# A change to a kernel

A Trainium2 kernel in Tile for eight cores. Each change is traced through the code before it is run; then its result is given, and at the end why.

## The inputs

From the reference program:

~~~python
D_MODEL = 1024
BATCH = 1
SEQ = 2048
DEPTH = 1
DEC_BATCH = 1
DEC_SEQ = 512
PAST_LEN = 128
N_MIXERS = 4
D_FF = 4 * D_MODEL
EPS = 1e-6
POOL_WINDOWS = (2, 4, 8, 16)
N_POOL_GROUPS = len(POOL_WINDOWS)
POOL_GROUP = D_MODEL // N_POOL_GROUPS
CONV_WIDTH = 31
SGU_WIDTH = D_MODEL
SGU_HEADS = 4
SGU_HEAD_DIM = SGU_WIDTH // SGU_HEADS
SGU_CHUNK = 128
FNET_GROUPS = 4
FNET_GROUP = D_MODEL // FNET_GROUPS
N_POOL_LAYERS = (DEPTH - 0 + N_MIXERS - 1) // N_MIXERS
N_CONV_LAYERS = (DEPTH - 1 + N_MIXERS - 1) // N_MIXERS
N_SGU_LAYERS = (DEPTH - 2 + N_MIXERS - 1) // N_MIXERS
N_FNET_LAYERS = (DEPTH - 3 + N_MIXERS - 1) // N_MIXERS
kernel_name = "interleaved_pool_conv_sgu_fourier_encoder"
_drawn_inputs = setup_float32
def setup_float32(seed: int = 0) -> dict:
    key = jax.random.key(0)
    ks = jax.random.split(key, 32)
    D = D_MODEL
    def nrm(k, shape, scale):
        return jax.random.normal(k, shape, jnp.float32) * scale
    def gain(k, shape):
        return 1.0 + 0.05 * jax.random.normal(k, shape, jnp.float32)
    return {
        "x_prompt": nrm(ks[0], (BATCH, SEQ, D), 1.0),
        "x_sample": nrm(ks[1], (DEC_BATCH, DEC_SEQ, D), 1.0),
        "norm_mix_g": gain(ks[2], (DEPTH, D)),
        "norm_mlp_g": gain(ks[3], (DEPTH, D)),
        "w_up": nrm(ks[4], (DEPTH, D, D_FF), D ** -0.5),
        "w_down": nrm(ks[5], (DEPTH, D_FF, D), D_FF ** -0.5),
        "final_norm_g": gain(ks[6], (D,)),
        "pool_w": nrm(ks[7], (N_POOL_LAYERS, N_POOL_GROUPS, POOL_GROUP, POOL_GROUP), POOL_GROUP ** -0.5),
        "pool_scale": gain(ks[8], (N_POOL_LAYERS, D)),
        "conv_w_in": nrm(ks[9], (N_CONV_LAYERS, D, 2 * D), D ** -0.5),
        "conv_b_in": nrm(ks[10], (N_CONV_LAYERS, 2 * D), 0.02),
        "conv_dw": nrm(ks[11], (N_CONV_LAYERS, CONV_WIDTH, D), CONV_WIDTH ** -0.5),
        "conv_dw_b": nrm(ks[12], (N_CONV_LAYERS, D), 0.02),
        "conv_ln_g": gain(ks[13], (N_CONV_LAYERS, D)),
        "conv_ln_b": nrm(ks[14], (N_CONV_LAYERS, D), 0.02),
        "conv_w_out": nrm(ks[15], (N_CONV_LAYERS, D, D), D ** -0.5),
        "conv_b_out": nrm(ks[16], (N_CONV_LAYERS, D), 0.02),
        "sgu_w_in": nrm(ks[17], (N_SGU_LAYERS, D, 2 * SGU_WIDTH), D ** -0.5),
        "sgu_b_in": nrm(ks[18], (N_SGU_LAYERS, 2 * SGU_WIDTH), 0.02),
        "sgu_ln_g": gain(ks[19], (N_SGU_LAYERS, SGU_WIDTH)),
        "sgu_ln_b": nrm(ks[20], (N_SGU_LAYERS, SGU_WIDTH), 0.02),
        "sgu_ws": nrm(ks[21], (N_SGU_LAYERS, SGU_HEADS, SGU_CHUNK, SGU_CHUNK), SGU_CHUNK ** -0.5),
        "sgu_bs": gain(ks[22], (N_SGU_LAYERS, SGU_HEADS, SGU_CHUNK)),
        "sgu_w_out": nrm(ks[23], (N_SGU_LAYERS, SGU_WIDTH, D), SGU_WIDTH ** -0.5),
        "sgu_b_out": nrm(ks[24], (N_SGU_LAYERS, D), 0.02),
        "fnet_w_out": nrm(ks[25], (N_FNET_LAYERS, D, D), D ** -0.5),
        "fnet_b_out": nrm(ks[26], (N_FNET_LAYERS, D), 0.02),
    }
def setup_float32(seed=0):
    import zlib
    import numpy as np
    out = dict(_drawn_inputs(seed))
    spreads = {}
    factors = {}
    for name, (base, spread) in spreads.items():
        noise = np.random.default_rng([zlib.crc32(name.encode()), seed]).standard_normal(out[name].shape)
        drawn = base * np.exp(spread * noise) if base else spread * noise
        out[name] = __import__('jax').numpy.asarray(drawn.astype(out[name].dtype))
    for name, factor in factors.items():
        out[name] = (out[name] * factor).astype(out[name].dtype)
    return out
def setup_inputs():
    return {k: jnp.asarray(v).astype(jnp.bfloat16) for k, v in setup_float32(0).items()}
~~~

## The kernel

This version passes the check below.

~~~python
from contextlib import ExitStack
import ml_dtypes
import numpy as np
import concourse.bass as bass
from concourse import mybir
from concourse.libnrt import PhysicalAddress, get_dma_mask_from_physical, physical_to_logical_core_id
D = 1024
F = 4096
S_P = 2048
S_S = 512
NP_ = 256
NS_ = 64
NT = NP_ + NS_
WINS = (2, 4, 8, 16)
EPS = 1e-6
KT = D // 128
FT = F // 128
DS = D // 2 + 1
ROWS = (128, 128, 112)
REACH = (((0, 136, 0),), ((120, 256, 0),), ((0, 8, 0), (248, 320, 8)))
WID = (136, 136, 80)
PITCH = (144, 144, 80)
BOFF = (0, 4 * PITCH[0], 4 * (PITCH[0] + PITCH[1]))
NBAND = 4 * sum(PITCH)
TOEP = 144
NSTAT = 4 * TOEP
NEND = 4 * WID[2] + NS_
def input_shard_spec():
    return {}
def _rank0_of(arm):
    first = arm.logical - arm.logical % 8
    for k in range(128):
        if physical_to_logical_core_id(k, arm.node_id_4) == first:
            return PhysicalAddress.from_phys(k, node_id=arm.node_id_4)
    raise AssertionError(first)
def _inside(g, t, lo, hi, win):
    a, b = np.maximum(t - win // 2, lo), np.minimum(t + win // 2, hi)
    return (g >= a) & (g < b), b - a
def _table():
    r, t = np.arange(128)[:, None], np.arange(TOEP)[None] - 8
    stat = [_inside(r, t, -999, 999, win)[0] / win - (r == t) for win in WINS]
    ends = np.zeros((8, ROWS[2], NEND), np.float32)
    for pid in range(8):
        own = 256 * pid
        rows_s = min(max(64 * pid - 8, 0), S_S - 80) + np.arange(80)[:, None]
        rows_p = np.concatenate([max(own - 8, 0) + np.arange(16), min(own + 248, S_P - 16) + np.arange(16)])[:, None]
        cols_s = 64 * pid + np.arange(64)[None]
        cols_p = own + np.concatenate([np.arange(8), 248 + np.arange(8)])[None]
        mine = (rows_p >= own) & (rows_p < own + 256)
        for w, win in enumerate(WINS):
            o = w * WID[2]
            full, cnt = _inside(rows_s, cols_s, 0, S_S, win)
            ends[pid, :80, o + 16:o + 80] = full / cnt - (rows_s == cols_s)
            full, cnt = _inside(rows_p, cols_p, 0, S_P, win)
            ends[pid, 80:, o:o + 16] = full / cnt - mine * _inside(rows_p, cols_p, -9999, 9999, win)[0] / win
        ends[pid, :80, 4 * WID[2]:] = rows_s == cols_s
    return np.concatenate(stat, 1).astype(ml_dtypes.bfloat16), ends.astype(ml_dtypes.bfloat16)
def kernel(tc, ins, outs):
    nc = tc.nc
    bf, f32 = mybir.dt.bfloat16, mybir.dt.float32
    AF, OP = mybir.ActivationFunctionType, mybir.AluOpType
    ENG = mybir.EngineType
    ts = bass.ts
    stat_np, ends_np = _table()
    stat_t = nc.inline_tensor(stat_np, name="band_table")
    ends_t = nc.inline_tensor(ends_np, name="ends_table")
    x_p, x_s = ins["x_prompt"][0], ins["x_sample"][0]
    w_up = ins["w_up"][0].rearrange("(k p) f -> p k f", p=128)
    w_dn = ins["w_down"][0].rearrange("(k p) d -> p k d", p=128)
    pool_w = ins["pool_w"][0].rearrange("g (c p) e -> p (g c) e", p=128)
    out_p, out_s = outs[0][0], outs[1][0]
    with ExitStack() as st:
        E = st.enter_context
        c = E(tc.sbuf_pool(name="c", bufs=1))
        wup_pool = E(tc.sbuf_pool(name="wup", bufs=5))
        wk = E(tc.sbuf_pool(name="wk", bufs=3))
        ps = E(tc.psum_pool(name="ps", bufs=8))
        pro = tc.sbuf_pool(name="pro", bufs=1)
        pr = pro.__enter__()
        def bank():
            return ps.tile([128, 512], f32, name="mm")
        pw = pr.tile([128, 8, 256], bf, name="pw")
        gv = pr.tile([24, 128], bf, name="gv")
        scb = pr.tile([128, D], bf, name="scb")
        xt = [pr.tile([128, D], bf, name=f"xt{r}") for r in range(3)]
        stat = c.tile([128, NSTAT], bf, name="stat")
        ends = pr.tile([ROWS[2], NEND], bf, name="ends")
        ident = c.tile([128, 128], bf, name="ident")
        nc.gpsimd.memset(ident[:], 0.0)
        nc.gpsimd.affine_select(out=ident[:], in_=ident[:], compare_op=OP.not_equal, fill=1.0, base=0, pattern=[[-1, 128]], channel_multiplier=1)
        ident = ident[:]
        for i, n in enumerate(("norm_mix_g", "norm_mlp_g")):
            nc.gpsimd.dma_start(out=gv[8 * i:8 * i + 8], in_=ins[n][0].rearrange("(k p) -> k p", p=128))
        nc.gpsimd.dma_start(out=gv[16:24], in_=ins["final_norm_g"].rearrange("(k p) -> k p", p=128))
        for arm in tc.SwitchCoreId([ENG.SP]):
            rank = arm.logical % 8
            own, s0 = 256 * rank, min(max(64 * rank - 8, 0), S_S - 80)
            before, after = max(own - 8, 0), min(own + 248, S_P - 16)
            nc.sync.dma_start(out=xt[0][:], in_=x_p[own:own + 128, :])
            nc.sync.dma_start(out=xt[1][:], in_=x_p[own + 128:own + 256, :])
            nc.sync.dma_start(out=xt[2][0:80], in_=x_s[s0:s0 + 80, :])
            nc.sync.dma_start(out=xt[2][80:96], in_=x_p[before:before + 16, :])
            nc.sync.dma_start(out=xt[2][96:112], in_=x_p[after:after + 16, :])
            nc.sync.dma_start(out=scb[0:32, 0:512], in_=ins["pool_scale"][0:1, 0:512].to_broadcast([32, 512]))
            nc.sync.dma_start(out=stat[:], in_=stat_t[:, :])
            nc.sync.dma_start(out=ends[:], in_=ends_t[rank])
        nc.sync.dma_start(out=pw[:, 0:4], in_=pool_w[:, 0:4])
        nc.sync.dma_start(out=scb[:, 512:D], in_=ins["pool_scale"][0:1, 512:D].to_broadcast([128, 512]))
        nc.sync.dma_start(out=pw[:, 4:8], in_=pool_w[:, 4:8])
        wub = []
        wdn = c.tile([128, FT, D], bf, name="wdn")
        def load_up(b):
            t = wup_pool.tile([128, KT, 512], bf, name="wub")
            for h in range(2 if b < 3 else 1):
                ks = slice(4 * h, 4 * h + 4) if b < 3 else slice(0, KT)
                nc.sync.dma_start(out=t[:, ks], in_=w_up[:, ks, ts(b, 512)])
            wub.append(t)
        for b in range(FT // 4):
            load_up(b)
        for h in range(2):
            for b in range(4):
                nc.sync.dma_start(out=wdn[:, ts(b, 8), ts(h, 512)], in_=w_dn[:, ts(b, 8), ts(h, 512)])
        g3b = c.tile([128, D], bf, name="g3b")
        nc.sync.dma_start(out=g3b[:], in_=ins["final_norm_g"].rearrange("(o d) -> o d", o=1).to_broadcast([128, D]))
        warm = c.tile([128, 512], bf, name="warm")
        nc.vector.memset(warm[:], 1.0)
        ones = warm[:, 0:128]
        epst = c.tile([128, 1], f32, name="epst")
        nc.vector.memset(epst[:], EPS)
        ssq = pr.tile([128, 6], f32, name="ssq")
        nc.vector.memset(ssq[:], 1.0)
        rest = pr.tile([128, 3], f32, name="rest")
        rms = pr.tile([128, 4], f32, name="rms")
        nc.scalar.activation(out=rms[:, 3:4], in_=epst[:], func=AF.Sqrt)
        gcol = c.tile([128, 24], f32, name="gcol")
        pws = pr.tile([128, 8, 256], bf, name="pws")
        diag = c.tile([128, KT, 128], bf, name="diag")
        junk = pr.tile([128, D], bf, name="junk")
        junk2 = [pr.tile([128, 640], bf, name=f"junk2_{r}") for r in range(3)]
        s1 = pr.tile([128, 3], f32, name="s1")
        band = pr.tile([128, NBAND], bf, name="band")
        dT = pr.tile([128, KT, NT], bf, name="dT")
        sq2 = pr.tile([128, KT, NT], bf, name="sq2")
        pad = [c.tile([128, 128], bf, name=f"pad{i}") for i in range(4)]
        x2g = c.tile([128, KT, NT], bf, name="x2g")
        x2r = c.tile([128, KT, NT], bf, name="x2r")
        a2T = c.tile([128, FT, NT], bf, name="a2T")
        xtok = [c.tile([128, KT, 128], bf, name=f"xtok{i}") for i in range(2)]
        s2b = c.tile([128, NT], f32, name="s2b")
        rms2 = c.tile([128, NT], f32, name="rms2")
        def dve_square(r, part, a, b):
            nc.vector.scalar_tensor_tensor(out=junk2[r][0:ROWS[r], 0:b - a], in0=xt[r][0:ROWS[r], a:b], scalar=1.0,
                                           in1=xt[r][0:ROWS[r], a:b], op0=OP.mult, op1=OP.mult,
                                           accum_out=ssq[0:ROWS[r], part:part + 1])
        def act_square(r, part, a, b):
            nc.scalar.activation(out=junk[0:ROWS[r], a:b], in_=xt[r][0:ROWS[r], a:b], func=AF.Square,
                                 accum_out=ssq[0:ROWS[r], part:part + 1])
        def invert(r):
            nc.vector.reciprocal(s1[0:ROWS[r], r:r + 1], rms[0:ROWS[r], r:r + 1])
        def scale_band(r, w0, w1):
            n = ROWS[r]
            to = band[0:n, BOFF[r] + w0 * PITCH[r]:BOFF[r] + w1 * PITCH[r]]
            if r < 2:
                to = to.rearrange("p (w c) -> p w c", w=w1 - w0)[:, :, 0:WID[r]]
                fr = stat[:, w0 * TOEP:w1 * TOEP].rearrange("p (w c) -> p w c", w=w1 - w0)[:, :, 8 - 8 * r:8 - 8 * r + WID[r]]
            else:
                fr = ends[:, w0 * WID[2]:w1 * WID[2]]
            nc.vector.tensor_scalar(out=to, in0=fr, scalar1=s1[0:n, r:r + 1], scalar2=None, op0=OP.mult)
        with tc.manual_schedule(engines={ENG.PE, ENG.DVE, ENG.Activation, ENG.Pool}):
            wp = bank()
            def spin(n):
                for i in range(n):
                    nc.tensor.matmul(wp[:], lhsT=ones, rhs=warm[:], start=True, stop=True)
            for p in range(32, 128, 32):
                nc.gpsimd.tensor_copy(scb[p:p + 32, 0:512], scb[0:32, 0:512])
            def scale_pool(eng, a, n, half=None):
                cols = slice(0, 256) if half is None else ts(half, 128)
                eng.tensor_tensor(
                    out=pws[:, a:a + n, cols].rearrange("p (g c) e -> p g c e", c=2),
                    in0=pw[:, a:a + n, cols].rearrange("p (g c) e -> p g c e", c=2),
                    in1=scb[:, 128 * a:128 * (a + n)].rearrange("p (g c e) -> p g c e", g=n // 2, c=1)[:, :, :, cols].to_broadcast([128, n // 2, 2, 256 if half is None else 128]),
                    op=OP.mult)
            px, pd = {}, {}
            def place(e, homes=None, rs=(0, 1, 2)):
                if e not in px:
                    px[e] = [(0, NT, home[e] if e < 2 else bank(), 0)] if homes is None else [(0, 192, homes[0], 320), (192, NT, homes[1], 320)]
                for r in rs:
                    a, b = ((0, 128), (128, 256), (256, 320))[r]
                    for lo, hi, t, at in px[e]:
                        l, h = max(lo, a), min(hi, b)
                        if l >= h:
                            continue
                        rhs = ident[:, l - a:h - a] if r < 2 else ends[0:80, 4 * WID[2]:]
                        n = ROWS[r] if r < 2 else 80
                        nc.tensor.matmul(t[:, at + l - lo:at + h - lo], lhsT=xt[r][0:n, ts(e, 128)], rhs=rhs,
                                         start=(l == lo and e != 4), stop=False, skip_group_check=True)
            pd[5] = wp
            for k in range(2, 5):
                pd[k] = bank()
            home = [bank(), bank()]
            early = ((0, None), (1, None), (2, (pd[2], pd[3])), (3, (pd[4], pd[5])), (4, home))
            pd[0], pd[1] = bank(), bank()
            spin(6)
            for r in range(2):
                if r:
                    spin(1)
                for e, homes in early:
                    place(e, homes, (r,))
            def root(r):
                n = ROWS[r]
                nc.scalar.activation(out=rms[0:n, r:r + 1], in_=ssq[0:n, 2 * r:2 * r + 1], func=AF.Sqrt, scale=1.0 / D, bias=rest[0:n, r:r + 1])
            def share(r):
                n = ROWS[r]
                nc.vector.tensor_scalar(out=rest[0:n, r:r + 1], in0=ssq[0:n, 2 * r + 1:2 * r + 2], scalar1=1.0 / D, scalar2=EPS, op0=OP.mult, op1=OP.add)
            act_square(0, 0, 0, 512)
            dve_square(0, 1, 512, D)
            share(0)
            act_square(1, 2, 0, 448)
            dve_square(1, 3, 448, D)
            root(0)
            act_square(2, 4, 0, 608)
            dve_square(2, 5, 608, D)
            share(1)
            share(2)
            gps = pd[0][:, NT:NT + 24]
            nc.tensor.matmul(gps, lhsT=gv[:], rhs=ident[0:24, 0:24], start=True, stop=True, skip_group_check=True)
            for e, homes in early:
                place(e, homes, (2,))
            root(1)
            root(2)
            nc.scalar.activation(out=gcol[:], in_=gps, func=AF.Copy)
            invert(0)
            scale_band(0, 0, 4)
            invert(1)
            invert(2)
            scale_band(1, 0, 1)
            scale_band(2, 0, 4)
            scale_band(1, 1, 4)
            scale_pool(nc.vector, 0, 2, 0)
            scale_pool(nc.gpsimd, 0, 2, 1)
            for h in range(2):
                scale_pool(nc.gpsimd, 2, 2, h)
            for g in range(2, 4):
                scale_pool(nc.gpsimd, 2 * g, 2)
            def pooled(k, r):
                for i, (a, b, o) in enumerate(REACH[r]):
                    o += BOFF[r] + (k // 2) * PITCH[r]
                    nc.tensor.matmul(pd[k][:, a:b], lhsT=xt[r][0:ROWS[r], ts(k, 128)], rhs=band[0:ROWS[r], o:o + b - a],
                                     start=(r == 0 and k not in (2, 3, 4, 5)), stop=(r == 2 and i == 1), skip_group_check=True)
            def drain_pooled(k):
                if k % 2:
                    nc.scalar.activation(out=dT[:, k], in_=pd[k][:, 0:NT], func=AF.Copy, scale=gcol[:, k:k + 1])
                else:
                    nc.vector.tensor_scalar(out=dT[:, k], in0=pd[k][:, 0:NT], scalar1=gcol[:, k:k + 1], scalar2=None, op0=OP.mult)
            def fold(b, a):
                nc.vector.tensor_tensor(out=sq2[:, a], in0=sq2[:, a], in1=sq2[:, b], op=OP.add)
            def mix(e):
                g = e // 2
                for cc in range(2):
                    for lo, hi, t, at in px[e]:
                        nc.tensor.matmul(t[:, at:at + hi - lo], lhsT=pws[:, 2 * g + cc, ts(e % 2, 128)], rhs=dT[:, 2 * g + cc, lo:hi],
                                         start=False, stop=(cc == 1), skip_group_check=True)
            def settle(e):
                for lo, hi, t, at in px[e]:
                    nc.scalar.activation(out=x2r[:, e, lo:hi], in_=t[:, at:at + hi - lo], func=AF.Copy)
                nc.vector.tensor_scalar(out=x2g[:, e], in0=x2r[:, e], scalar1=gcol[:, 8 + e:9 + e], scalar2=None, op0=OP.mult)
                if e % 2 or e == 6:
                    nc.vector.tensor_tensor(out=sq2[:, e], in0=x2r[:, e], in1=x2r[:, e], op=OP.mult)
                else:
                    nc.gpsimd.tensor_tensor(out=sq2[:, e], in0=x2r[:, e], in1=x2r[:, e], op=OP.mult)
            for k in range(6):
                pooled(k, 0)
            for ks in ((0, 1), (2, 3, 4, 5)):
                for r in (1, 2):
                    for k in ks:
                        pooled(k, r)
                        if r == 2:
                            drain_pooled(k)
            zz = []
            def up_k(ft, k):
                b = wub[ft // 4]
                nc.tensor.matmul(zz[ft][:, 0:NT], lhsT=b[:, k, ts(ft % 4, 128)], rhs=x2g[:, k], start=(k == 0), stop=(k == KT - 1))
            def more_pooled(k):
                pd[k] = bank()
                for r in range(3):
                    pooled(k, r)
                drain_pooled(k)
            mix(0)
            mix(1)
            more_pooled(6)
            settle(0)
            settle(1)
            mix(2)
            settle(2)
            more_pooled(7)
            mix(3)
            settle(3)
            zz.append(bank())
            zz.append(bank())
            for k in range(KT):
                for ft in range(2):
                    up_k(ft, k)
                for e in {1: (4,), 2: (5,), 3: (6, 7)}.get(k, ()):
                    if e > 4:
                        place(e)
                    mix(e)
                    settle(e)
            for j in range(4, KT):
                nc.gpsimd.tensor_scalar(out=diag[:, j], in0=ident, scalar1=gcol[:, 16 + j:17 + j], scalar2=None, op0=OP.mult)
            for t in pad:
                nc.gpsimd.memset(t[:], 0.0)
            def up_evac(ft):
                t = wk.tile([128, NT], bf, name="relu")
                nc.vector.scalar_tensor_tensor(out=t[:], in0=zz[ft][:, 0:NT], scalar=0.0, in1=s2b[:], op0=OP.max, op1=OP.mult)
                nc.scalar.activation(out=a2T[:, ft], in_=t[:], func=AF.Square)
            def up(ft):
                zz.append(bank())
                for k in range(KT):
                    up_k(ft, k)
            fold(7, 6)
            fold(5, 4)
            fold(6, 4)
            fold(3, 2)
            fold(1, 0)
            fold(2, 0)
            fold(4, 0)
            up(2)
            up(3)
            q = bank()
            nc.tensor.matmul(q[:, 0:NT], lhsT=ones, rhs=sq2[:, 0], start=True, stop=True)
            nc.scalar.activation(out=rms2[:], in_=q[:, 0:NT], func=AF.Sqrt, scale=1.0 / D, bias=epst[:])
            nc.vector.reciprocal(s2b[:], rms2[:])
            for ft in range(4):
                up_evac(ft)
            blocks = [(ci, bd, bt) for ci in range(2) for bd in range(4) for bt in range(4)]
            for ft in range(4, FT):
                up(ft)
                up_evac(ft)
                for ci, bd, bt in blocks[32 * (ft - 4) // (FT - 4):32 * (ft - 3) // (FT - 4)]:
                    t0 = 128 * ci + 32 * bt
                    nc.vector.transpose(out=xtok[ci][32 * bt:32 * bt + 32, :, 32 * bd:32 * bd + 32],
                                        in_=x2r[32 * bd:32 * bd + 32, :, t0:t0 + 32])
            pro.__exit__(None, None, None)
            rvp = E(tc.sbuf_pool(name="rvp", bufs=1, reuse_waits="tile"))
            near = [rvp.tile([128, 3, D], bf, name=f"near{i}") for i in range(2)]
            far = [rvp.tile([128, 4, D], bf, name=f"far{i}") for i in range(2)]
            near.append(rvp.tile([128, 2, DS], f32, name="near2"))
            far.append(rvp.tile([128, 2, DS], f32, name="far2"))
            os_near = rvp.tile([128, 2, D], bf, name="os_near")
            os_far = rvp.tile([128, 2, D], bf, name="os_far")
            ysend = rvp.tile([64, DS], f32, name="ysend")
            ysend_y = ysend[:].bitcast(bf)
            nc.gpsimd.memset(near[2][:], 0.0)
            nc.gpsimd.memset(far[2][:], 0.0)
            shared = [t[:] for t in near + far]
            cc = E(tc.collective(replica_groups=[list(range(8))], shared_outs=shared, sems=7))
            GROUPS = (((1, 2, 3, 4, 5, 6, 7),), ((1, 2), (3, 4, 5), (6, 7)), ((1, 2), (3, 4, 5), (6, 7)))
            FIRST = (0, 1, 4)
            def slot(ci, r):
                if ci < 2:
                    return near[ci][:, r - 1] if r < 4 else far[ci][:, r - 4]
                if r < 4:
                    return near[2][64:128, 0] if r == 3 else near[2][64 * (r - 1):64 * r, 1]
                return far[2][64 * (r % 2):64 * (r % 2) + 64, (r - 4) // 2]
            def send(ci, src, a, b, first=False, last=False):
                for arm in tc.SwitchCoreId([ENG.Pool]):
                    rank = arm.logical % 8
                    if rank == 0:
                        if first:
                            cc.wait_entry_barrier(synchronizes=shared)
                        if last:
                            for g, ranks in enumerate(GROUPS[ci]):
                                cc.wait_inc(cc.sems[FIRST[ci] + g], (3 if ci == 2 else 1) * sum(16 if r < 4 else 8 for r in ranks),
                                            acquire=[near[0][:], far[0][:]] if ci == 0 else [slot(ci, r) for r in ranks])
                        continue
                    to = _rank0_of(arm)
                    dst = slot(ci, rank)[:, a:b]
                    sem = cc.sems[FIRST[ci] + [g for g, ranks in enumerate(GROUPS[ci]) if rank in ranks][0]]
                    cc.remote_dma(dst, src[:, a:b], remote_sem=sem, pid=to.pnc, routing_id=to.rid,
                                  dma_engine_mask=get_dma_mask_from_physical(arm.pa.phys, to.phys))
            def store(*pairs):
                for arm in tc.SwitchCoreId([ENG.SP]):
                    if arm.logical % 8 == 0:
                        for to, fr in pairs:
                            nc.sync.dma_start(out=to, in_=fr)
            def gather(ci, yo):
                send(ci, yo, 0, D, first=(ci == 0), last=True)
                dst = out_p.rearrange("(r c p) d -> c p r d", c=2, p=128)[ci]
                if ci == 0:
                    store((dst[:, 0], yo[:]), (dst[:, 1:4], near[0][:]), (dst[:, 4:8], far[0][:]))
                else:
                    store((dst[:, 0], yo[:]), (dst[:, 1:3], near[1][:, 0:2]), (dst[:, 3], near[1][:, 2]),
                          (dst[:, 4:6], far[1][:, 0:2]), (dst[:, 6:8], far[1][:, 2:4]))
            def down(j, c0, n, mid):
                m = bank()
                fuse = c0 == 256 and j == KT - 1
                if fuse:
                    nc.tensor.matmul(m[:, 0:n], lhsT=ident, rhs=x2r[:, j, c0:c0 + n], start=True, stop=False)
                for f in range(FT):
                    nc.tensor.matmul(m[:, 0:n], lhsT=wdn[:, f, ts(j, 128)], rhs=a2T[:, f, c0:c0 + n],
                                     start=(f == 0 and not fuse), stop=(f == FT - 1))
                    if f == 20 and mid:
                        mid()
                u = wk.tile([128, 128], bf, name="u") if n == 128 else pad[j % 2]
                sq = pad[2] if fuse else wk.tile([128, 128], bf, name="sq")
                if fuse:
                    nc.scalar.activation(out=sq[:, 0:n], in_=m[:, 0:n], func=AF.Square)
                    nc.scalar.activation(out=u[:, 0:n], in_=m[:, 0:n], func=AF.Copy)
                else:
                    nc.vector.tensor_tensor(out=u[:, 0:n], in0=m[:, 0:n], in1=x2r[:, j, c0:c0 + n], op=OP.add)
                    nc.scalar.activation(out=sq[:, 0:n], in_=u[:, 0:n], func=AF.Square)
                return u, sq
            def add_up(j, sq, acc):
                if j == 0:
                    nc.gpsimd.tensor_copy(acc[0][:, 0:64], sq[:, 0:64])
                elif j < KT - 1:
                    nc.gpsimd.tensor_tensor(out=acc[j == KT - 2][:, 0:64], in0=acc[0][:, 0:64], in1=sq[:, 0:64], op=OP.add)
            def to_rows(j, ug, bds):
                to = ysend_y[:, 0:D].rearrange("p (k d) -> p k d", d=128)
                for bd in bds:
                    for bt in range(2):
                        nc.vector.transpose(out=to[32 * bt:32 * bt + 32, j - 1:j + 1, 32 * bd:32 * bd + 32],
                                            in_=ug[32 * bd:32 * bd + 32, :, 32 * bt:32 * bt + 32])
            def post(j, u, sq, y, ss, acc):
                if j == KT - 1:
                    nc.tensor.matmul(ss[:, 0:1], lhsT=acc[1][:], rhs=ones[:, 0:1], start=True, stop=False)
                    nc.tensor.matmul(ss[:, 0:1], lhsT=sq[:], rhs=ones[:, 0:1], start=False, stop=True)
                nc.tensor.matmul(y[:, ts(j - 4, 128)], lhsT=u[:], rhs=diag[:, j], start=True, stop=True)
            def root3(n, ss):
                r3 = wk.tile([128, 1], f32, name="r3")
                nc.scalar.activation(out=r3[0:n], in_=ss[0:n, 0:1], func=AF.Sqrt, scale=1.0 / D, bias=epst[0:n])
                return r3
            z = c.tile([128, D], bf, name="z")
            zg = c.tile([128, D], bf, name="zg")
            def down_rows(ci):
                yo = c.tile([128, D], bf, name=f"yo{ci}")
                ss = wk.tile([128, 4], f32, name="ss")
                xr = xtok[ci][:].rearrange("p k d -> p (k d)")
                for h in range(2):
                    m = bank()
                    hs = ts(h, 512)
                    for f in range(FT):
                        nc.tensor.matmul(m[:], lhsT=a2T[:, f, ts(ci, 128)], rhs=wdn[:, f, hs], start=(f == 0), stop=(f == FT - 1))
                    nc.vector.tensor_tensor(out=z[:, hs], in0=m[:], in1=xr[:, hs], op=OP.add)
                    nc.scalar.activation(out=yo[:, hs], in_=z[:, hs], func=AF.Square, accum_out=ss[:, h:h + 1])
                    eng = nc.vector if h else nc.gpsimd
                    eng.tensor_tensor(out=zg[:, hs], in0=z[:, hs], in1=g3b[:, hs], op=OP.mult)
                    if h == 0:
                        nc.vector.tensor_scalar(out=ss[:, 2:3], in0=ss[:, 0:1], scalar1=1.0 / D, scalar2=EPS, op0=OP.mult, op1=OP.add)
                r3 = wk.tile([128, 1], f32, name="r3")
                nc.scalar.activation(out=r3[:], in_=ss[:, 1:2], func=AF.Sqrt, scale=1.0 / D, bias=ss[:, 2:3])
                def rest():
                    s3 = wk.tile([128, 1], f32, name="s3")
                    nc.vector.reciprocal(s3[:], r3[:])
                    nc.scalar.activation(out=yo[:, 0:512], in_=zg[:, 0:512], func=AF.Copy, scale=s3[:])
                    nc.vector.tensor_scalar(out=yo[:, 512:1024], in0=zg[:, 512:1024], scalar1=s3[:], scalar2=None, op0=OP.mult)
                    gather(ci, yo)
                return rest
            def scale_rows(eng, to, fr, h=None):
                s3 = fr[:, D // 2:DS]
                fr = fr.bitcast(bf)[:, 0:D] if h is None else fr.bitcast(bf)[:, ts(h, 512)]
                if eng is nc.scalar:
                    eng.activation(out=to, in_=fr, func=AF.Copy, scale=s3)
                else:
                    eng.tensor_scalar(out=to, in0=fr, scalar1=s3, scalar2=None, op0=OP.mult)
            def sample_post(j, y, ss):
                if j == 5:
                    nc.scalar.activation(out=ysend_y[:, 512:768], in_=y[0:64, 0:256], func=AF.Copy)
                elif j == 6:
                    nc.scalar.activation(out=ysend_y[:, 768:896], in_=y[0:64, 256:384], func=AF.Copy)
                    send(2, ysend, 256, 448)
                elif j == 7:
                    r3 = root3(64, ss)
                    nc.vector.tensor_copy(ysend_y[:, 896:D], y[0:64, 384:512])
                    nc.vector.reciprocal(ysend[:, D // 2:DS], r3[0:64])
                    send(2, ysend, 448, DS, last=True)
                    dst = out_s.rearrange("(s q) d -> q s d", q=128)
                    scale_rows(nc.vector, os_near[0:64, 0], ysend[:])
                    for h in range(2):
                        scale_rows(nc.vector, os_near[:, 1, ts(h, 512)], near[2][:, 1], h)
                    scale_rows(nc.scalar, os_near[64:128, 0], near[2][64:128, 0])
                    for h in range(2):
                        scale_rows(nc.vector, os_far[:, h], far[2][:, h])
                    store((out_s[0:64], os_near[0:64, 0]), (out_s[64:192, 0:512], os_near[:, 1, 0:512]),
                          (out_s[64:192, 512:D], os_near[:, 1, 512:D]), (dst[:, 2], os_far[:, 0]),
                          (out_s[192:256], os_near[64:128, 0]), (dst[:, 3], os_far[:, 1]))
            down_rows(0)()
            later = [down_rows(1)]
            pend = None
            y = bank()
            ss = bank()
            acc = (wk.tile([128, 128], f32, name="acc"), pad[3])
            ug = ready = None
            for j in range(KT):
                u, sq = down(j, 256, 64, pend)
                pend = None
                while later:
                    later.pop()()
                add_up(j, sq, acc)
                if ready:
                    to_rows(*ready)
                    ready = None
                    if j == 4:
                        send(2, ysend, 0, 256)
                if j < 4:
                    if j % 2 == 0:
                        ug = wk.tile([128, 2, 64], bf, name="ug")
                    nc.scalar.activation(out=ug[:, j % 2], in_=u[:, 0:64], func=AF.Copy, scale=gcol[:, 16 + j:17 + j])
                    if j % 2:
                        ready = (j, ug, range(4))
                    continue
                def pend(a=(j, u, sq, y, ss, acc)):
                    post(*a)
                    sample_post(a[0], y, ss)
            pend()
~~~

## The check

Each version is built for the chip and then run in the instruction-level simulator with its race detector on. The run must end, and the outputs must be finite and agree with the reference within bounds. A version can fail by a data race, a semaphore race, a deadlock, NaN or inf, wrong values, a read of memory that it has not written, or a refusal by the build. The simulator fills memory that was never written with NaN and refuses most reads of bytes that still belong to an earlier tile. Tile gives a tile its slot at its first write; tiles of one tag take their slots in the order in which the code first writes them, while other ready work may be reordered; a deadlock over slots is found when the kernel is built.

## Change 1, to the kernel above

~~~diff
--- before.py
+++ after.py
@@ -370,7 +370,7 @@
                             cc.wait_entry_barrier(synchronizes=shared)
                         if last:
                             for g, ranks in enumerate(GROUPS[ci]):
-                                cc.wait_inc(cc.sems[FIRST[ci] + g], (3 if ci == 2 else 1) * sum(16 if r < 4 else 8 for r in ranks),
+                                cc.wait_inc(cc.sems[FIRST[ci] + g], (2 if ci == 2 else 1) * sum(16 if r < 4 else 8 for r in ranks),
                                             acquire=[near[0][:], far[0][:]] if ci == 0 else [slot(ci, r) for r in ranks])
                         continue
                     to = _rank0_of(arm)
@@ -466,14 +466,14 @@
             def sample_post(j, y, ss):
                 if j == 5:
                     nc.scalar.activation(out=ysend_y[:, 512:768], in_=y[0:64, 0:256], func=AF.Copy)
+                    send(2, ysend, 0, 384)
                 elif j == 6:
                     nc.scalar.activation(out=ysend_y[:, 768:896], in_=y[0:64, 256:384], func=AF.Copy)
-                    send(2, ysend, 256, 448)
                 elif j == 7:
                     r3 = root3(64, ss)
                     nc.vector.tensor_copy(ysend_y[:, 896:D], y[0:64, 384:512])
                     nc.vector.reciprocal(ysend[:, D // 2:DS], r3[0:64])
-                    send(2, ysend, 448, DS, last=True)
+                    send(2, ysend, 384, DS, last=True)
                     dst = out_s.rearrange("(s q) d -> q s d", q=128)
                     scale_rows(nc.vector, os_near[0:64, 0], ysend[:])
                     for h in range(2):
@@ -500,8 +500,6 @@
                 if ready:
                     to_rows(*ready)
                     ready = None
-                    if j == 4:
-                        send(2, ysend, 0, 256)
                 if j < 4:
                     if j % 2 == 0:
                         ug = wk.tile([128, 2, 64], bf, name="ug")
~~~

### Trace

1. The hunks in order.
 - `send`, rank 0 branch: the `wait_inc` multiplier for ci == 2 goes from 3 to 2. It touches `cc.sems[4]` to `cc.sems[6]`.
 - `sample_post`: a new `send(2, ysend, 0, 384)` at j == 5, `send(2, ysend, 256, 448)` gone at j == 6, and the last send now starts at 384 instead of 448. These touch `ysend`, `near[2]` and `far[2]`.
 - Main loop: `send(2, ysend, 0, 256)` after `to_rows` at j == 4 is removed.

2. Do the sends still cover the row? `ysend` is [64, 513] f32. The new ranges are 0:384 and 384:513, which meet at 384 and end at DS = 513. There is no gap and no overlap. `slot(2, r)` yields 513 columns for each rank, so `[:, a:b]` stays in bounds, and source and destination are both 64 rows of the same width.

3. Is every byte of 0:384 written before the first send? In the bf16 view it is columns 0:768.
 - `to_rows(1, ug, range(4))` runs in the j = 2 trip and writes blocks 0 and 1, bf16 0:256.
 - The pair made at j = 3 becomes `ready` and runs in the j = 4 trip, writing blocks 2 and 3, bf16 256:512.
 - `sample_post(5)` is called from `pend` inside `down(6)` at f == 20. Its preceding line writes `ysend_y[:, 512:768]` from `y[0:64, 0:256]`.
 
 The y columns are `ts(j - 4, 128)` for j = 4 and 5, written by `post` at f == 20 of `down(5)` and of `down(6)`. All 768 columns have a traced writer ahead of the send, under the same tile.

4. Is 384:513 written before the last send? bf16 768:896 comes from the j == 6 copy, during `down(7)`. bf16 896:1024 comes from the VectorE copy at j == 7. Column 512 comes from `reciprocal(ysend[:, D // 2:DS], ...)`. All three precede `send(2, ysend, 384, DS, last=True)` in the code. The ACT copy no longer has a send of its own after it, but the final send reads its bytes, so its dependency moves there.

5. Can a later write overtake the first send's read? The trips after it write f32 columns 384:448, 448:512 and 512. None falls below 384, so an in-flight read of 0:384 meets no writer.

6. Semaphore counts. The constants `16 if r < 4 else 8` give the increment per transfer from a rank. Each non-zero rank now runs two transfers per semaphore.
 - Group (1, 2): 2 × (16 + 16) = 64; waited 2 × 32 = 64.
 - Group (3, 4, 5): 2 × (16 + 8 + 8) = 64; waited 64.
 - Group (6, 7): 2 × (8 + 8) = 32; waited 32.
 
 Could a partial set of transfers meet the wait? The threshold is the full total, so every increment is needed. This agrees with the Trainium skill's DMA page: only the full completion count says that the data has landed. ci = 0 and 1 keep multiplier 1, one send each, and semaphores 0 to 3.

7. Could the wait be met before some arm sends? Rank 0 executes `continue` at j == 5 with `first` and `last` false, so it waits for nothing there. Its wait sits only at j == 7. Reads of `near[2]` and `far[2]` by `scale_rows` follow it, with `acquire` listing each slot.

8. Queue neighbours on Pool. Before the new send stand `add_up(5)` and gather 1's sends; after it stands `add_up(6)`. The send needs an ACT copy, which needs `post(5)` on TensorE. Those TensorE instructions come before matmul f = 21 of j = 6 and need only u and `diag` for j = 5. In ACT order the copy precedes the j = 6 square. Nothing it needs lies behind `add_up(6)`, so there is no cycle. Removing the j == 4 send takes only Pool's wait on the transposes, and the later send reads those same bytes.

9. Entry barrier and transfer form: is the remote memory ready? `wait_entry_barrier` remains in rank 0's arm of the ci = 0 send, and the memsets of `near[2]` and `far[2]` precede the collective, whose `shared_outs` names both. Partition ranges and engine masks stay as they were; rows are 1536 and 516 bytes. No SBUF or PSUM allocation changes.

10. Weighing: no fault came out. The riskiest new access is the wider read of `ysend` 0:384, closed by the copy to `ysend_y[:, 512:768]` directly above it and by the earlier `to_rows`. The count is closed by two sends against multiplier 2. The forecast is a pass.

Verdict before the run: it passes the check (chance of passing: 94 in 100).

### Result

The version passed the check.

## Why change 1 passed

A near version deadlocked:

~~~text
concourse.bass_interp.DeadlockException: Deadlock detected!
 Core 0 deadlocked waiting for Sem96 (barrier_Pool_Activation_PE_DVE_SP_gather), sem=1 is_ge 4 in instruction I-24782
 Core 0 deadlocked waiting for Sem106 (collective_5_88), sem=64 is_ge 96 in instruction I-34348
~~~

From that version to this one:

~~~diff
--- before.py
+++ after.py
@@ -371,5 +371,5 @@
                         if last:
                             for g, ranks in enumerate(GROUPS[ci]):
-                                cc.wait_inc(cc.sems[FIRST[ci] + g], (3 if ci == 2 else 1) * sum(16 if r < 4 else 8 for r in ranks),
+                                cc.wait_inc(cc.sems[FIRST[ci] + g], (2 if ci == 2 else 1) * sum(16 if r < 4 else 8 for r in ranks),
                                             acquire=[near[0][:], far[0][:]] if ci == 0 else [slot(ci, r) for r in ranks])
                         continue
~~~

The easiest place to break was the count on the sample row's semaphores. The change cuts each non-zero rank's sends for ci == 2 from three to two: `send(2, ysend, 0, 384)` and `send(2, ysend, 384, DS, last=True)`. Rank 0's announced total must follow, and `(2 if ci == 2 else 1) * sum(16 if r < 4 else 8 for r in ranks)` does that: 64, 64 and 32 for the three groups, equal to what two sends per rank add.

The near version differs only in that line and kept 3, so it announced 96, 96 and 48. Its message shows `sem=64 is_ge 96` on `collective_5_88`, likely `cc.sems[5]` for ranks 3, 4 and 5: 2 × (16 + 8 + 8) = 64 arrived and 96 was asked. The pending barrier at `sem=1 is_ge 4` is likely a consequence, with other engines never reaching it.

The rule is settled for these tools: this core's later accesses of the `acquire=` buffers wait for the announced count, and so does the kernel's end.

The data holds too. `to_rows` and the copy to `ysend_y[:, 512:768]` fill f32 columns 0:384 before the first send, and later writes touch only 384 upward.

The trace in hindsight. The forecast was right. Step 6 decided it: its totals 64, 64 and 32 recount correctly, and the near version's 64 against 96 confirms, for that group, the sum of 32 per send that the step took from the constants. Steps 2 to 5 recount correctly as well: 384 joins 384, and bf16 768 is f32 column 384. One wording is false in step 7: "Its wait sits only at j == 7". `cc.wait_inc` there only declares the count; the `scale_rows` reads of the acquired slots, and the kernel's end, do the waiting. The conclusion stands, since those reads come after the declaration. The pass settles the simulator's view of steps 3 and 8; nothing was run on a chip.

To carry over. When sends that share a remote semaphore are merged or split, recompute the receiver's announced total for every group from the new number of sends, and check that each moved range is fully written before its send.
